# A change to a kernel

A Trainium2 kernel in raw Bass. Each change is traced through the code before it is run; then its result is given, and at the end why.

## The inputs

From the reference program:

~~~python
D_MODEL = 1024
BATCH = 1
SEQ = 256
DEPTH = 2
GRID_W = 64
CTX_LEN = 256
N_MIXERS = 2
N_HYENA = (DEPTH + N_MIXERS - 1) // N_MIXERS
N_MLSTM = DEPTH // N_MIXERS
N_SUB = 3
N_MOD = 3 * N_SUB
D_FF = 2816
NORM_EPS = 1e-6
POS_BASE = 10000.0
HY_ORDER = 2
HY_SHORT = 3
HY_EMB = 33
HY_BANDS = (HY_EMB - 1) // 2
HY_FILT_HIDDEN = 64
HY_DECAY_SLOW = -math.log(1e-2) / 1.5
HY_DECAY_FAST = -math.log(1e-2) / 0.3
ML_INNER = 2 * D_MODEL
ML_HEADS = 4
ML_HEAD_DIM = ML_INNER // ML_HEADS
ML_QKV_BLOCK = 4
ML_CONV = 3
ML_CHUNK = 64
ML_NORM_EPS = 1e-5
ML_FGATE_BIAS_LO = 3.0
ML_FGATE_BIAS_HI = 6.0
kernel_name = 'hyena_mlstm_macaron_dit'
~~~

The reference program's inputs, by name, type and shape:

~~~text
x: float32 [1, 256, 1024]
c: float32 [1, 1024]
ctx: float32 [1, 256, 1024]
c_ctx: float32 [1024]
ada_w: float32 [2, 1024, 9216]
ada_b: float32 [2, 9216]
norm_g: float32 [2, 3, 1024]
final_g: float32 [1024]
ffn_w_in: float32 [2, 2, 1024, 5632]
ffn_w_out: float32 [2, 2, 2816, 1024]
hy_w_in: float32 [1, 1024, 3072]
hy_b_in: float32 [1, 3072]
hy_conv_w: float32 [1, 3, 3072]
hy_conv_b: float32 [1, 3072]
hy_f_w1: float32 [1, 33, 64]
hy_f_b1: float32 [1, 64]
hy_f_w2: float32 [1, 64, 64]
hy_f_b2: float32 [1, 64]
hy_f_w3: float32 [1, 64, 4096]
hy_f_b3: float32 [1, 4096]
hy_f_freq: float32 [1, 2, 64]
hy_log_decay: float32 [1, 2, 2, 1024]
hy_skip: float32 [1, 2, 1024]
hy_w_out: float32 [1, 1024, 1024]
hy_b_out: float32 [1, 1024]
ml_w_up: float32 [1, 1024, 4096]
ml_conv_w: float32 [1, 3, 2048]
ml_conv_b: float32 [1, 2048]
ml_w_q: float32 [1, 512, 4, 4]
ml_w_k: float32 [1, 512, 4, 4]
ml_w_v: float32 [1, 512, 4, 4]
ml_w_gate: float32 [1, 6144, 16]
ml_b_gate: float32 [1, 16]
ml_norm_g: float32 [1, 2048]
ml_skip: float32 [1, 2048]
ml_w_down: float32 [1, 2048, 1024]
~~~

## The kernel

This version passes the check below. Parts that the changes do not touch are left out, as marked.

~~~python
import math
from contextlib import ExitStack
import numpy as np
import concourse.bass as bass
from concourse import mybir
F32 = mybir.dt.float32
F32R = mybir.dt.float32r
ALU = mybir.AluOpType
ACT = mybir.ActivationFunctionType
P = 128
D = 1024
KT = D // P
CTX = 256
LAT = 256
TOK = CTX + LAT
FF = 2816
FT = FF // P
NFI = FF // 256
# ... lines 19 to 26 left out
FILT = 64
# ... lines 28 to 34 left out
ALLC, CTXC, LATC = slice(0, TOK), slice(0, CTX), slice(CTX, TOK)
# ... lines 36 to 49 left out
def build(nc, dram):
    at, n_vec = column_places()
    with ExitStack() as ctx:
# ... lines 53 to 58 left out
        def over(name, shape, offset, dt=F32):
            return nc.alloc_sbuf_tensor_at(name, shape, dt, offset=offset)
        def sem(name):
            return ctx.enter_context(nc.semaphore(name))
        h = fixed("h", [P, KT, TOK])
        act_at = place[0]
# ... lines 65 to 73 left out
        scr_at = place[0]
# ... lines 75 to 90 left out
        def col(name, i=0, n=1):
            return vec[:, at[name] + i:at[name] + i + n]
# ... lines 93 to 96 left out
        ada_w = over("ada_w", [P, 2, D], ada_at + 8192)
        ada_prod = over("ada_prod", [P, D], scr_at + FT * TOK * 4)
        nrm = scr_at + 32768
        tn = over("tn", [P, 4, TOK], nrm)
        sq = over("sq", [P, 2, TOK], nrm + 8192)
        diag = over("diag", [P, 4, P], nrm + 12288)
        sq_sum = over("sq_sum", [P, TOK], nrm + 14336)
        w3aug = over("w3aug", [P, 2, 2, 512], scr_at)
# ... lines 105 to 117 stand in the diff
                  over("ada_in3", [P, 4, 512], kst_at + 16384)[:], over("ada_in4", [P, 4, 512], kst_at + 24576)[:]]
        kst = over("kst", [P, 2, 4, D], kst_at)
        hyp = scratch
# ... lines 121 to 123 left out
        zt = over("zt", [P, 2, 2, 512], act_at)
# ... lines 125 to 145 left out
        mask = over("mask", [P, 2, P], ada_at + 14336)
# ... lines 147 to 153 left out
        ps = ctx.enter_context(nc.psum_tensor("ps", [P, 8, 512], F32))
        s_const, s_tok, s_pos = sem("const_loaded"), sem("tokens_loaded"), sem("pos_loaded")
# ... lines 156 to 162 left out
        ada_used, ada_evac, ada_cols, ada_mods = sem("ada_used"), sem("ada_evac"), sem("ada_cols"), sem("ada_mods")
# ... lines 164 to 167 left out
        h_ready, sq_ready, ss_done, std_ready = sem("h_ready"), sem("sq_ready"), sem("ss_done"), sem("std_ready")
        rstd_ready, diag_ready, rb_ready = sem("rstd_ready"), sem("diag_ready"), sem("rb_ready")
        tn_ready, uhi_ready, u_ready = sem("tn_ready"), sem("uhi_ready"), sem("u_ready")
# ... lines 171 to 174 left out
        silu_done, mul_done = sem("silu_done"), sem("mul_done")
        in_hi, in_lo, y_done = sem("in_hi"), sem("in_lo"), sem("y_done")
        f_pe, f_act, f_dve = sem("filter_pe"), sem("filter_act"), sem("filter_dve")
# ... lines 178 to 199 left out
        OUT_BLOCKS = [G_FFN[0] + 22, G_HYOUT, G_FFN[1] + 22, G_FFN[2] + 22, G_MLDN, G_FFN[3] + 22]
        OUT_N = [NFO, 4, NFO, NFO, 8, NFO]
        NORM_BLOCKS = [0] + [g + n for g, n in zip(OUT_BLOCKS, OUT_N)]
# ... lines 203 to 209 stand in the diff
            return 6 if n else 4
        def head_bank(hd):
            return 6 if hd else 5
# ... lines 213 to 217 left out
        ROW = {s: i + 1 for i, s in enumerate(
            ("zero", "gsum0", "gsum1", "i0", "f0", "i1", "f1", "abs", "lf", "cum0", "cum1", "cum2", "cum3", "g",
             "max0", "max1", "max2", "max3", "m"))}
        PE_F = {s: i + 1 for i, s in enumerate(
# ... lines 222 to 241 stand in the diff
        block = ctx.enter_context(nc.Block())
        @block.sync
        def _(sp):
            def load_w(g, i=0):
                if g >= 2:
                    sp.wait_ge(w_lo_done, g - 1 + 2 * i)
                src = dram["w_stream"][g] if isinstance(i, int) else \
                    dram["w_stream"][bass.ds(g + 2 * i, 1)].rearrange("a p n -> (a p) n")
                sp.dma_start(w_raw[:, g % 2, :], src).then_inc(w_loaded[g % 2], 16)
# ... lines 251 to 254 left out
            sp.dma_start(fsmall[:], dram["fsmall"]).then_inc(s_mlp, 16)
            sp.dma_start(vec[:], dram["vec"]).then_inc(s_mlp, 16)
            def filter_unit(u):
                if u >= 2:
                    sp.wait_ge(f_pe, PE_F[f"taps{u - 2}_1"])
                    sp.wait_ge(f_act, ACT_F[f"window{u - 2}_1"])
                sp.dma_start(w3aug[0:FILT + 1, u % 2], dram["w3aug"][u]).then_inc(s_w3[u], 16)
                sp.dma_start(edecay[:, u % 2].rearrange("p d c -> p (d c)"),
                             dram["log_decay"][u].to_broadcast([P, 1024])).then_inc(s_decay[u], 16)
            filter_unit(0)
            sp.dma_start(dft_f[:], dram["dft_f"]).then_inc(s_fdft, 16)
# ... lines 266 to 276 stand in the diff
            sp.dma_start(dft_h[:], dram["dft_f"]).then_inc(s_dft, 16)
            sp.dma_start(dft_i[:], dram["dft_i"]).then_inc(s_dft, 16)
            load_pairs(38, 5)
            load_w(48)
            sp.wait_ge(pw_done, 8)
            for kind in range(3):
                sp.dma_start(wg4[:, kind], dram["wg4"][kind]).then_inc(s_bdt, 16)
            sp.dma_start(w4[:], dram["w4"]).then_inc(s_bdt, 16)
            load_pairs(49, 33)
            sp.wait_ge(adaw_used, 2 * ADA_TILES)
            sp.dma_start(bd[:, 0], dram["bd"][0]).then_inc(bd_loaded[0], 16)
            sp.dma_start(bd[:, 1], dram["bd"][1]).then_inc(bd_loaded[1], 16)
# ... lines 289 to 306 left out
        def _(pool):
# ... lines 308 to 343 left out
        def _(act):
# ... lines 345 to 370 left out
            def affine(n, cols):
# ... lines 372 to 375 left out
                for k in range(KT):
                    if k > 0 or cols != ALLC:
                        act.wait_ge(tn_ready, 8 * n + k + 1)
                    for c, cd in SEQS:
                        if c.start >= cols.start:
# ... lines 381 to 385 left out
                            last = act.activation(act_hi[:, k, c], tn[:, k % 4, c], ACT.Identity,
# ... lines 387 to 390 left out
            def ffn_in(f, cols, first_out):
                g0 = G_FFN[f]
                def step(p, i=0):
                    if p > 0 or f > 0:
                        act.wait_ge(mul_done, NFI * f + p + i)
                    act.wait_ge(w_used, g0 + 2 * p + 1 + 2 * i)
                    if p == 0:
                        split_w(g0 + 2)
                    act.activation(silu_g[:, :, cols], ps[:, 0:2, cols], ACT.Silu).then_inc(silu_done, 1)
                    if p > 0:
                        split_w(g0 + 2 * p + 2, i)
                    if p == NFI - 1:
                        first_out()
                    split_w(g0 + 2 * p + 3, i)
# ... lines 405 to 417 stand in the diff
                def split_in(b, i=0):
                    if b < 2:
# ... lines 420 to 428 left out
                def step(b, i=0):
                    split_w(g0 + b + 2, i)
                    if b + 2 < nb:
                        split_in(b + 2, i)
                def first():
                    split_in(0)
                    split_in(1)
                def rest():
                    loops = 0 if o == 4 else (nb - 3) // 2
                    if loops:
                        with act.Fori(0, loops) as i:
                            step(0, i)
                            step(1, i)
                    for b in range(2 * loops, nb - 1):
                        step(b)
                return first, rest
            act.wait_ge(s_mlp, 32)
            act.wait_ge(cond_zero, 1)
            act.activation(cond_pad[:, :, 0:2], col("cond", 0, 16).rearrange("p (k c) -> p k c", c=2),
# ... lines 448 to 464 stand in the diff
                if q > 0:
                    act.wait_ge(ada_cols, q)
                act.activation(ada_part[:], ps[:, 4, :], ACT.Copy).then_inc(ada_evac, 1)
            def tap_squares(u):
                act.wait_ge(f_dve, DVE_F[f"taps{u}_1"])
                if u > 0:
# ... lines 471 to 506 stand in the diff
            def hidden_tiles(cols):
                return lambda b, i: hidden[:, bass.ds(2 * b + 4 * i, 2), cols]
            def ffn(f, n, cols):
                first, rest = out_proj(n, cols, hidden_tiles(cols), lambda e, b: e.wait_ge(in_free, 2 * f + b + 1))
                ffn_in(f, cols, first)
# ... lines 512 to 518 stand in the diff
            affine(1, ALLC)
            def hy_in(j, i=0):
# ... lines 521 to 558 left out
            first, rest = out_proj(1, ALLC, lambda b, i: hyp[:, 2 * b:2 * b + 2, :],
# ... lines 560 to 692 left out
            first, rest = out_proj(4, LATC, lambda b, i: ym[:, bass.ds(2 * b + 4 * i, 2), :],
# ... lines 694 to 703 left out
        def _(dve):
# ... lines 705 to 721 left out
            def ada_bias(q):
                dve.wait_ge(ada_cols, q + 1)
                b = vec[:, bass.ds(at["ada_b"] + 4 * q, 4)].rearrange("p (a b) -> p a b", b=1)
                dve.tensor_tensor(mods[:, bass.ds(4 * q, 4), :], ps[:, 5, 0:8].rearrange("p (a b) -> p a b", b=2),
                                  b.to_broadcast([P, 4, 2]), ALU.add).then_inc(ada_mods, 1)
# ... lines 727 to 773 left out
            def scaled(n, cols, final=False):
# ... lines 775 to 778 left out
                def lo(k):
# ... lines 780 to 782 left out
                    for c, cd in SEQS:
                        if c.start >= cols.start:
                            last = dve.scalar_tensor_tensor(act_lo[:, k, c], tn[:, k % 4, c],
# ... lines 786 to 788 left out
                for k in range(KT):
# ... lines 790 to 796 left out
                    for c, cd in SEQS:
                        if c.start >= cols.start:
                            if k == 0 and c == LATC and 2 <= n <= 4:
                                dve.wait_ge(rb_ready, spreads(n) + 2)
                            last = dve.scalar_tensor_tensor(tn[:, k % 4, c], h[:, k, c], coef_a[:, n, k, cd:cd + 1],
                                                            ps[:, rb[c.start], c], ALU.mult, ALU.mult)
                            if k == 0 and c == CTXC:
                                last.then_inc(tn_half, 1)
                    last.then_inc(tn_ready, 1)
# ... lines 806 to 811 left out
            def add_squares(n, m, cols):
                dve.wait_ge(sq_ready, 8 * (n - 1) + m + 1)
                if m > 1:
# ... lines 815 to 821 stand in the diff
                    if p == NFI - 1:
                        first_out()
                    if ada:
                        ada_tile(c0 + 4 * p, i)
                        ada_tile(c0 + 4 * p + 1, i)
                    dve.wait_ge(silu_done, NFI * f + p + 1 + i)
                    dve.wait_ge(w_used, g0 + 2 * p + 2 + 2 * i)
                    dve.tensor_tensor(hidden[:, bass.ds(2 * p + 2 * i, 2), cols], silu_g[:, :, cols],
                                      ps[:, 2:4, cols], ALU.mult).then_inc(mul_done, 1)
                    split_w(g0 + 2 * p + 3, i)
                    if ada:
# ... lines 833 to 845 stand in the diff
                step(NFI - 1, 0, n_ada == NFI)
            def out_proj(o, cols):
# ... lines 848 to 859 left out
                def step(b, i=0):
                    split_w(g0 + b + 2, i)
                    if b + 2 < nb:
                        split_in(b + 2, src, i)
                def first():
                    split_in(0, src)
                    split_in(1, src)
                def rest(c0=None):
# ... lines 868 to 883 left out
                    for m in range(KT):
                        dve.wait_ge(y_done, 8 * o + m + 1)
                        for c, cd in SEQS:
                            if c.start >= cols.start:
                                last = dve.scalar_tensor_tensor(h[:, m, c], ps[:, m, c], coef_g[:, o, m, cd:cd + 1],
                                                                h[:, m, c], ALU.mult, ALU.add)
                                if m == KT - 1 and c == CTXC:
                                    last.then_inc(h_half, 1)
                        last.then_inc(h_ready, 1)
# ... lines 893 to 906 stand in the diff
            c2 = float(np.float32(np.round((two_pi - c1) * 2 ** 22) / 2 ** 22))
            c3 = float(np.float32(two_pi - c1 - c2))
            pi32 = float(np.nextafter(np.float32(math.pi), np.float32(0)))
            magic = 1.5 * 2 ** 23
            X, N = fmlp[0:FILT, 0, :], fmlp[0:FILT, 1, :]
            for stage in range(2):
                n = DVE_F[f"arg{stage}_0"] - 1
                dve.wait_ge(f_pe, PE_F[f"mlp{stage}"])
                bias = col("f_b1" if stage == 0 else "f_b2")[0:FILT]
                dve.tensor_scalar(X, ps[0:FILT, 2, 0:256], bias, col("f_freq", stage)[0:FILT],
                                  ALU.add, ALU.mult).then_inc(f_dve, 1)
                dve.wait_ge(f_dve, n + 1)
                dve.tensor_scalar(N, X, 1.0 / two_pi, magic, ALU.mult, ALU.add).then_inc(f_dve, 1)
                dve.wait_ge(f_dve, n + 2)
                dve.tensor_scalar(N, N, magic, None, ALU.subtract).then_inc(f_dve, 1)
                dve.wait_ge(f_dve, n + 3)
                dve.scalar_tensor_tensor(X, N, -c1, X, ALU.mult, ALU.add).then_inc(f_dve, 1)
                dve.wait_ge(f_dve, n + 4)
                dve.scalar_tensor_tensor(X, N, -c2, X, ALU.mult, ALU.add).then_inc(f_dve, 1)
                dve.wait_ge(f_dve, n + 5)
                dve.scalar_tensor_tensor(X, N, -c3, X, ALU.mult, ALU.add).then_inc(f_dve, 1)
                dve.wait_ge(f_dve, n + 6)
# ... lines 929 to 938 stand in the diff
                if u > 0:
                    dve.wait_ge(f_pe, PE_F[f"re{u - 1}"])
                k = fk3 if u == 3 else fk
                dve.tensor_tensor(fsd[:, 1], k[:, 0], k[:, 1], ALU.subtract).then_inc(f_dve, 1)
                dve.tensor_tensor(fsd[:, 0], k[:, 0], k[:, 1], ALU.add).then_inc(f_dve, 1)
            def spectrum_out(u, part):
                dve.wait_ge(f_act, ACT_F[f"{('re', 'im')[part]}{u}"])
                even = ps[:, spectrum_banks(u, part)[0], :]
                k = kst[:, u // 2, 2 * part:2 * part + 2, u % 2 * 512:u % 2 * 512 + 512]
                dve.tensor_tensor(k[:, 0], even, k[:, 1], ALU.add)
                dve.tensor_tensor(k[:, 1], even, k[:, 1], ALU.subtract).then_inc(f_dve, 1)
            def add_taps(u):
                dve.wait_ge(f_act, ACT_F[f"squares{u}"])
                q = fsq3 if u == 3 else fsq
                dve.tensor_tensor(q[:, 0], q[:, 0], q[:, 1], ALU.add).then_inc(f_dve, 1)
                dve.wait_ge(f_dve, DVE_F[f"half{u}"])
                dve.tensor_tensor(q[:, 0, 0], q[:, 0, 0], q[:, 0, 1], ALU.add).then_inc(f_dve, 1)
# ... lines 956 to 993 stand in the diff
                dve.tensor_tensor(col("hy_skip", 0, 16), col("hy_skip", 0, 16), rn, ALU.mult).then_inc(f_dve, 1)
                dve.reciprocal(rn, rn).then_inc(f_dve, 1)
                dve.wait_ge(f_dve, DVE_F["rstd"])
                for first in (at["hy_conv_w"], at["hy_conv_w"] + 24, at["hy_conv_w"] + 48, at["hy_conv_b"]):
# ... lines 998 to 1004 stand in the diff
            def conv(dst, t, w0, wn, b0, tile, i, per, step_sem):
                def c(first):
                    return vec[:, bass.ds(first + tile + per * i, 1)]
                n = 3 * tile + 3 * per * i
                dve.tensor_scalar(dst, pad[:, t, :, 1:257], c(w0 + wn), c(b0), ALU.mult, ALU.add).then_inc(step_sem, 1)
                dve.wait_ge(step_sem, n + 1)
                dve.scalar_tensor_tensor(dst, pad[:, t, :, 0:256], c(w0), dst, ALU.mult, ALU.add).then_inc(step_sem, 1)
                dve.wait_ge(step_sem, n + 2)
                dve.scalar_tensor_tensor(dst, pad[:, t, :, 2:258], c(w0 + 2 * wn), dst,
                                         ALU.mult, ALU.add).then_inc(step_sem, 1)
# ... lines 1015 to 1098 left out
            first, rest = out_proj(1, ALLC)
# ... lines 1100 to 1109 left out
            def gate_weights():
# ... lines 1111 to 1116 left out
                for kind in range(3):
                    ins = dve.tensor_tensor(wg4[:, kind, :, 0:2], wg4[:, kind, :, 0:2], wg4[:, kind, :, 2:4], ALU.add)
                ins.then_inc(comb_step, 1)
                dve.wait_ge(comb_step, 2)
                for kind in range(3):
                    ins = dve.tensor_tensor(wg4[:, kind, :, 0], wg4[:, kind, :, 0], wg4[:, kind, :, 1], ALU.add)
                ins.then_inc(comb_step, 1)
# ... lines 1124 to 1130 stand in the diff
            dve.memset(gsum[:], 0.0).then_inc(pad_zero, 1)
            for j in range(8):
                for t in range(2):
# ... lines 1134 to 1203 left out
            def gate_heads(g, halves):
                dve.wait_ge(z_evac, 8)
                for half in halves:
                    c0 = 8 * g + 4 * half
# ... lines 1208 to 1249 left out
            first, rest = out_proj(4, LATC)
# ... lines 1251 to 1261 left out
        def _(pe):
            def keep_warm(bank, n):
                for _ in range(n):
                    mm = pe.matmul(ps[0:32, bank, 0:256], cond_pad[:, 0, :],
                                   cond_pad[:].rearrange("p k c -> p (k c)"), start=True, stop=True)
                return mm
# ... lines 1268 to 1285 left out
            def in_pair(g, cols, norm_n):
# ... lines 1287 to 1289 left out
                def high(k, x, first):
                    for t in range(2):
                        pe.matmul(ps[:, t, x], wh[0][:, k, c[t]], act_hi[:, k, x], start=first, stop=False,
                                  skip_group_check=True)
                        pe.matmul(ps[:, t, x], wl[0][:, k, c[t]], act_hi[:, k, x], start=False, stop=False,
                                  skip_group_check=True)
                    for t in range(2):
                        pe.matmul(ps[:, 2 + t, x], wh[1][:, k, c[t]], act_hi[:, k, x], start=first, stop=False,
                                  skip_group_check=True)
                def low(k):
                    pe.wait_ge(u_ready, 8 * norm_n + k + 1)
                    for t in range(2):
                        mm = pe.matmul(ps[:, t, cols], wh[0][:, k, c[t]], act_lo[:, k, cols], start=False, stop=k == KT - 1,
                                       skip_group_check=True)
# ... lines 1304 to 1323 left out
                for t in range(2):
                    for k in range(KT):
                        pe.matmul(ps[:, 2 + t, cols], wh[1][:, k, c[t]], act_lo[:, k, cols], start=False, stop=False,
                                  skip_group_check=True)
# ... lines 1328 to 1333 left out
            def ada_half(q, s):
                if s == 0 and (not isinstance(q, int) or q > 0):
                    pe.wait_ge(ada_evac, q)
                j = 2 * q + s
                pe.wait_ge(ada_loaded[j % 5], 16 * (j // 5 + 1))
                for k in range(4):
                    mm = pe.matmul(ps[32 * k:32 * k + 32, 4, :], cond_pad[:, 4 * s + k, :], ada_in[j % 5][:, k, :],
                                   start=s == 0, stop=s == 1)
                mm.then_inc(ada_used, 1)
            def ada_pair(q):
                ada_half(q, 0)
                ada_half(q, 1)
            def ada_turn(q):
                pe.wait_ge(ada_evac, q + 1)
                if not isinstance(q, int) or q > 0:
                    pe.wait_ge(ada_mods, q)
                for t in range(4):
                    mm = pe.matmul(ps[:, 5, 2 * t:2 * t + 2], ada_part[:, t * P:t * P + P], col("cond_sel", 0, 2),
                                   start=True, stop=True)
                mm.then_inc(ada_cols, 1)
            def square_sums(n, cols):
# ... lines 1355 to 1358 left out
                for t in range(w):
                    if w == 4 and t == 0:
                        pe.wait_ge(sq_half, n)
                    elif t == w - 2:
                        pe.wait_ge(sq_ready, 8 * n)
                    column(t, sq[:, 1], True)
                pe.wait_ge(sq_added, 6 * n)
# ... lines 1366 to 1378 stand in the diff
                if 2 <= n <= 4:
                    pe.matmul(ps[:, rb_bank(n), CTXC], ones[:], diag[:, 0:2, :], start=True, stop=True).then_inc(rb_ready, 1)
                    pe.wait_ge(diag_ready, spreads(n) + 2)
                    pe.matmul(ps[:, 4, LATC], ones[:], diag[:, 2:4, :], start=True, stop=True).then_inc(rb_ready, 1)
                else:
                    pe.matmul(ps[:, rb_bank(n), cols], ones[:], diag[:, 0:w, :], start=True, stop=True).then_inc(rb_ready, 1)
            def skip_rows(u):
                if u == 0:
                    pe.wait_ge(f_dve, DVE_F["skip"])
# ... lines 1388 to 1399 left out
            def chain(n, cols):
# ... lines 1401 to 1412 left out
                else:
                    keep_warm(7, 2)
# ... lines 1415 to 1417 left out
                else:
                    keep_warm(7, 1 if 2 <= n <= 4 else 2)
            def ffn_in(f, n, cols):
# ... lines 1421 to 1440 stand in the diff
                f = {0: 0, 2: 1, 3: 2, 5: 3}.get(o)
                if o == 0:
                    pe.wait_ge(f_act, ACT_F["std"])
                def operands(b):
                    s, sw = b % 2, (g0 + b) % 2
                    wh = w_hi[:, sw, :].rearrange("p (k c) -> p k c", c=D)
                    wl = w_lo[:, sw, :].rearrange("p (k c) -> p k c", c=D)
                    return lambda k, m: ((wh[:, k, m * P:m * P + P], wl[:, k, m * P:m * P + P]),
                                         (act_hi[:, 2 * s + k, cols], act_lo[:, 2 * s + k, cols]))
                def step(b, i=0):
                    pe.wait_ge(w_lo_done, g0 + b + 1 + 2 * i)
                    pe.wait_ge(in_lo, IN_BEFORE[o] + b + 1 + 2 * i)
                    ops = operands(b)
                    order = range(KT)
                    if b == 0:
                        order = {1: (2, 3, 4, 5, 6, 7, 0, 1), 4: (6, 7, 0, 1, 2, 3, 4, 5)}.get(
                            o, (4, 5, 6, 7, 0, 1, 2, 3))
                    turns = [(k, m) for k in range(2) for m in order] if o != 4 or b else \
                        [(k, m) for m in order for k in range(2)]
                    for k, m in turns:
                        if b == 0 and k == 0:
                            if o == 1 and m == 0:
                                pe.wait_ge(z_done, 8)
                            elif o == 4 and m == 6:
                                pe.wait_ge(pv_evac, 8)
                            elif o == 4 and 2 <= m <= 5:
                                if m == 2:
                                    between()
                                pe.wait_ge(ym_step, 2 * m + 6)
                            elif f is not None and m == 0:
                                pe.wait_ge(mul_done, NFI * (f + 1))
                        w, x = ops(k, m)
                        mm = product(ps[:, m, cols], w, x, b == 0 and k == 0, False)
                    mm.then_inc(w_used, 1)
# ... lines 1475 to 1495 left out
            pe.matmul(ps[0:FILT, 2, 0:256], fsmall[0:EMB, 0:FILT], fsmall[0:EMB, FILT:FILT + 256],
                      start=True, stop=True).then_inc(f_pe, 1)
            keep_warm(7, 8)
            pe.wait_ge(f_act, ACT_F["sin0"])
            pe.matmul(ps[0:FILT, 2, 0:256], fsmall[0:FILT, FILT + 256:FILT + 320], fmlp[0:FILT, 2, :],
                      start=True, stop=True).then_inc(f_pe, 1)
# ... lines 1502 to 1514 stand in the diff
                pe.wait_ge(f_dve, DVE_F[("sum", "diff")[part] + str(u)])
                if u == 0:
                    pe.wait_ge(s_fdft, 16)
                for t in range(2):
                    mm = pe.matmul(ps[:, spectrum_banks(u, part)[t], :], dft_f[:, part, t, :], fsd[:, part, t], start=True, stop=True)
                mm.then_inc(f_pe, 1)
            def sums(u):
                pe.wait_ge(f_dve, DVE_F[f"all{u}"])
                for ct in range(4):
                    c = 16 + 4 * u + ct
# ... lines 1525 to 1549 stand in the diff
                if j >= 2:
                    pe.wait_ge(pad_ready, 2 * j - 2 + 4 * i)
                in_block(G_HYIN + j, i, 2 * (j % 2), ALLC)
            in_pair(G_HYIN, ALLC, 1)
            skip_rows(3)
            with pe.Fori(0, 4) as i:
# ... lines 1556 to 1638 left out
            def qkv(j):
# ... lines 1640 to 1652 left out
                for t in range(2):
                    tile = 2 * j + t
                    for kind, x in enumerate((xc_head[:, tile % HT, :], pad[:, t, :, 1:257])):
                        g = 64 * t + 32 * kind
                        pe.matmul(ps[g:g + 16, 7, :], w_comb[:, tile, kind, :], x, start=j == 0, stop=j == 7,
                                  skip_group_check=True)
# ... lines 1659 to 1768 left out
def constants():
# ... lines 1770 to 1778 left out
    back = np.stack([np.cos(theta.T), -np.sin(theta.T)]) / n
    mirror = back[:, ::-1][:, :P] * np.array([1.0, -1.0])[:, None, None]
    inv = np.stack([back[:, :P], mirror], axis=1).transpose(2, 0, 1, 3)
    feats = feats.reshape(P, 2, -1).transpose(1, 0, 2).reshape(n, -1)
    quarter = D // 4
    omega = (1.0 / (f(10000.0) ** (np.arange(quarter, dtype=f) / f(quarter)))).astype(f)
    rows = LAT // 64
# ... lines 1786 to 1797 stand in the diff
            ml_norm_g, ml_skip, ml_w_down):
    f = np.float32
    const = constants()
    at, n_vec = column_places()
    def in_blocks(w):
        return w.reshape(KT, P, -1, 256).transpose(2, 1, 0, 3).reshape(-1, P, BLK)
# ... lines 1804 to 1862 left out
    tokens = np.concatenate([np.asarray(ctx)[0], np.asarray(x)[0]]).T.reshape(KT, P, TOK).transpose(1, 0, 2)
# ... lines 1864 to 1882 left out
def kernel(**inputs):
# ... lines 1884 to 1887 left out
    dram = {k: nc.dram_tensor(k + "_dram", a.shape, mybir.dt.from_np(a.dtype), kind="ExternalInput").ap()
            for k, a in arrays.items()}
    dram["out"] = nc.dram_tensor("out_dram", (P, KT, LAT), F32, kind="ExternalOutput").ap()
# ... lines 1891 to 1894 left out
~~~

## The check

Each version is built for the chip and then run in the instruction-level simulator with its race detector on. The run must end, and the outputs must be finite and agree with the reference within bounds. A version can fail by a data race, a semaphore race, a deadlock, NaN or inf, wrong values, a read of memory that it has not written, or a refusal by the build. The simulator fills memory that was never written with NaN and refuses most reads of bytes that still belong to an earlier tile.

## Change 1, to the kernel above

~~~diff
--- before.py
+++ after.py
@@ -105,13 +105,15 @@
         edecay = over("edecay", [P, 2, 2, 512], scr_at + 8192)
         fsd = over("fsd", [P, 2, 2, 512], scr_at + 16384)
         dft_f = over("dft_f", [P, 2, 2, P], scr_at + 24576)
-        pos = over("pos", [P, KT, LAT], scr_at + 32768)
+        pos = over("pos", [P, 272], scr_at + 26624)
+        fsin = over("fsin", [P, 256], scr_at + 28672)
         window = over("window", [P, 2, 2, 512], w_lo_at + 4 * BLK)
-        fmlp = over("fmlp", [P, 4, 256], act_at)
+        window3 = over("window3", [P, 2, 2, 512], scr_at + 8192)
+        fmlp = over("fmlp", [P, 3, 256], act_at)
         fk = over("fk", [P, 2, 2, 512], act_at + 4096)
         hsq = over("hsq", [P, 3, 2, TOK], act_at + 12288)
         fsq = over("fsq", [P, 2, 2, 512], act_at + 24576)
-        fk3 = over("fk3", [P, 2, 2, 512], scr_at)
+        fk3 = over("fk3", [P, 2, 2, 512], scr_at + 32768)
         fsq3 = over("fsq3", [P, 2, 2, 512], scr_at + 8192)
         fsmall = over("fsmall", [P, 384], tmp_at)
         ada_in = [ada_raw[:, 0], ada_raw[:, 1], over("ada_in2", [P, 4, 512], w_hi_at + 4 * BLK)[:],
@@ -203,7 +205,9 @@
         def ss_col(n, t, w):
             return ps[:, t:t + w, 0] if n else ps[:, 0, t:t + w]
         def spectrum_banks(u, part):
-            return ((6, 7), (4, 0) if u == 3 else (2, 3))[part]
+            return (6, 7) if u == 3 or (part == 1) == (u == 2) else (2, 3)
+        def tap_bank(u, t):
+            return 6 if u == 3 else 2 * t
         def spreads(n):
             return n + max(0, min(n, 5) - 2)
         def rb_bank(n):
@@ -222,20 +226,20 @@
             ["mlp0", "mlp1", "taps0_0", "taps0_1",
              "taps1_0", "im0", "re0", "taps1_1", "sums0",
              "taps2_0", "im1", "re1", "taps2_1", "sums1",
-             "taps3_0", "im2", "re2", "taps3_1", "sums2",
-             "sums3", "im3", "re3"])}
+             "im2", "re2", "taps3_0", "sums2",
+             "taps3_1", "sums3", "im3", "re3"])}
         ACT_F = {s: i + 1 for i, s in enumerate(
-            ["sin0", "sin1", "decay0", "window0_0", "window0_1", "decay1",
-             "squares0", "window1_0", "im0", "window1_1", "re0",
-             "squares1", "decay2", "window2_0", "im1", "window2_1", "re1",
-             "squares2", "decay3", "window3_0", "im2", "window3_1", "re2", "hsq0", "hsq1", "hsq2",
-             "hsq3", "squares3", "im3", "re3", "std"])}
+            ["sin0", "decay0", "window0_0", "window0_1", "sin1",
+             "decay1", "window1_0", "squares0", "im0", "window1_1", "re0",
+             "decay2", "window2_0", "squares1", "im1", "window2_1", "re1", "hsq0", "hsq1",
+             "decay3", "window3_0", "squares2", "hsq2", "im2", "hsq3", "re2", "window3_1",
+             "squares3", "im3", "re3", "std"])}
         DVE_F = {s: i + 1 for i, s in enumerate(
             ["ones_row"] + [f"arg{g}_{k}" for g in range(2) for k in range(7)]
             + ["taps0_0", "taps0_1", "diff0", "sum0", "half0", "all0", "im0",
                "taps1_0", "re0", "taps1_1", "diff1", "sum1", "half1", "all1", "im1",
-               "taps2_0", "re1", "taps2_1", "diff2", "sum2", "half2", "all2", "im2",
-               "taps3_0", "hadd0", "hadd1", "re2", "taps3_1", "diff3", "sum3", "half3", "all3", "im3",
+               "taps2_0", "re1", "taps2_1", "diff2", "sum2", "half2", "all2", "hadd0", "im2",
+               "hadd1", "re2", "taps3_0", "taps3_1", "diff3", "sum3", "half3", "all3", "im3",
                "re3", "skip", "rstd", "folded"])}
         A_STEPS = 9
         R = slice(0, HEADS)
@@ -266,11 +270,11 @@
             filter_unit(1)
             sp.dma_start(ones[:], dram["ones"]).then_inc(s_const, 16)
             sp.dma_start(ident[:], dram["ident"]).then_inc(s_const, 16)
+            sp.dma_start(pos[:], dram["pos"]).then_inc(s_pos, 16)
+            sp.dma_start(h[:], dram["tokens"]).then_inc(s_tok, 16)
             filter_unit(2)
-            sp.dma_start(h[:], dram["tokens"]).then_inc(s_tok, 16)
-            sp.dma_start(pos[:], dram["pos"]).then_inc(s_pos, 16)
+            load_w(0)
             filter_unit(3)
-            load_w(0)
             load_w(1)
             load_pairs(2, 18)
             sp.wait_ge(adaw_used, 2 * ADA_FFN)
@@ -405,13 +409,18 @@
                 if f > 0:
                     act.activation(col("warm"), col("one"), ACT.Silu)
                 step(0)
+                p0 = 1
                 if f == 0:
+                    tap_squares(3)
+                    step(1)
                     spectrum_odd(3, 1)
+                    step(2)
                     spectrum_odd(3, 0)
                     act.activation(rnorm[:].rearrange("p o c -> p (o c)"), ps[:, 5, 16:32], ACT.Sqrt,
                                    bias=col("eps_filt")).then_inc(f_act, 1)
-                with act.Fori(0, NFI - 2) as i:
-                    step(1, i)
+                    p0 = 3
+                with act.Fori(0, NFI - 1 - p0) as i:
+                    step(p0, i)
                 step(NFI - 1)
             def out_proj(o, cols, src, first_ready):
                 g0, nb = OUT_BLOCKS[o], OUT_N[o]
@@ -448,17 +457,21 @@
                            ACT.Silu).then_inc(cond_ready, 1)
             def sine(stage):
                 act.wait_ge(f_dve, DVE_F[f"arg{stage}_6"])
-                act.activation(fmlp[0:FILT, 2 + stage, :], fmlp[0:FILT, 0, :], ACT.Sin).then_inc(f_act, 1)
+                act.activation(fsin[0:FILT] if stage else fmlp[0:FILT, 2, :], fmlp[0:FILT, 0, :],
+                               ACT.Sin).then_inc(f_act, 1)
             def decay(u):
                 act.wait_ge(s_decay[u], 16)
                 e = edecay[:, u % 2]
                 act.activation(e, e, ACT.Exp).then_inc(f_act, 1)
             def windows(u, t):
                 act.wait_ge(f_act, ACT_F[f"decay{u}"])
-                if u > 0:
-                    act.wait_ge(f_dve, DVE_F[f"taps{u - 1}_1"])
+                if 0 < u < 3:
+                    act.wait_ge(f_dve, DVE_F[f"taps{u - 1}_{t}"])
+                elif u == 3:
+                    act.wait_ge(f_act, ACT_F["window2_1" if t == 0 else "window3_0"])
                 for dr in range(2):
-                    last = act.activation(window[:, dr, t], edecay[:, u % 2, dr], ACT.Exp, scale=col("neg_t", t))
+                    last = act.activation(window3[:, t, dr] if u == 3 else window[:, dr, t], edecay[:, u % 2, dr],
+                                          ACT.Exp, scale=col("neg_t", t))
                 last.then_inc(f_act, 1)
             def ada_copy(q):
                 act.wait_ge(ada_used, 2 * q + 2)
@@ -471,36 +484,44 @@
                     act.wait_ge(f_pe, PE_F[f"sums{u - 1}"])
                 act.activation((fsq3 if u == 3 else fsq)[:], (fk3 if u == 3 else fk)[:], ACT.Square).then_inc(f_act, 1)
             def token_squares(b):
-                act.wait_ge(h_ready, 2 * b + 2)
+                act.wait_ge(h_ready, 4 * (b // 2) + 4)
                 act.activation(sq[:] if b == 3 else hsq[:, b], h[:, 2 * b:2 * b + 2, :], ACT.Square).then_inc(f_act, 1)
             def spectrum_odd(u, part):
                 act.wait_ge(f_pe, PE_F[f"{('re', 'im')[part]}{u}"])
                 act.activation(kst[:, u // 2, 2 * part + 1, u % 2 * 512:u % 2 * 512 + 512], ps[:, spectrum_banks(u, part)[1], :],
                                ACT.Copy).then_inc(f_act, 1)
             sine(0)
-            sine(1)
             decay(0)
             windows(0, 0)
             windows(0, 1)
+            sine(1)
             decay(1)
-            for u in range(3):
-                tap_squares(u)
-                if u > 0:
-                    decay(u + 1)
-                windows(u + 1, 0)
-                if u == 2:
-                    ada_copy(2)
-                spectrum_odd(u, 1)
-                windows(u + 1, 1)
-                spectrum_odd(u, 0)
-                if u < 2:
-                    ada_copy(u)
-            act.activation(col("warm"), col("one"), ACT.Sqrt)
+            windows(1, 0)
+            tap_squares(0)
+            ada_copy(0)
+            spectrum_odd(0, 1)
+            windows(1, 1)
+            spectrum_odd(0, 0)
+            decay(2)
+            windows(2, 0)
+            tap_squares(1)
+            ada_copy(1)
+            spectrum_odd(1, 1)
+            windows(2, 1)
+            spectrum_odd(1, 0)
             token_squares(0)
             token_squares(1)
+            decay(3)
+            windows(3, 0)
+            tap_squares(2)
+            ada_copy(2)
             token_squares(2)
+            spectrum_odd(2, 1)
             token_squares(3)
+            spectrum_odd(2, 0)
             split_w(0)
+            windows(3, 1)
+            act.activation(col("warm"), col("one"), ACT.Sqrt)
             ada_copy(3)
             root(0, ALLC)
             split_w(1)
@@ -512,7 +533,6 @@
                 rest()
                 squares(n + 1, cols)
             affine(0, ALLC)
-            tap_squares(3)
             act.wait_ge(cond_loaded, 16)
             act.activation(cond_bc[:], cond_bc[:], ACT.Silu).then_inc(cond_rows, 1)
             ffn(0, 0, ALLC)
@@ -815,7 +835,7 @@
                     dve.wait_ge(sq_added, 6 * (n - 1) + m - 1)
                 dve.tensor_tensor(sq_sum[:, cols], sq[:, 0, cols] if m == 1 else sq_sum[:, cols],
                                   sq[:, m % 2, cols], ALU.add).then_inc(sq_added, 1)
-            def ffn_in(f, cols, first_out, c0=0, n_ada=0, between=None):
+            def ffn_in(f, cols, first_out, c0=0, n_ada=0, between=()):
                 g0 = G_FFN[f]
                 def step(p, i=0, ada=False):
                     split_w(g0 + 2 * p + 2, i)
@@ -833,13 +853,17 @@
                         ada_tile(c0 + 4 * p + 2, i)
                         ada_tile(c0 + 4 * p + 3, i)
                 step(0, 0, n_ada > 0)
-                if between:
-                    between()
+                p0 = 1
+                for stage in between:
+                    stage()
+                    if stage is not between[-1]:
+                        step(p0, 0, p0 < n_ada)
+                        p0 += 1
                 inner = min(n_ada, NFI - 1)
-                if inner > 1:
-                    with dve.Fori(0, inner - 1) as i:
-                        step(1, i, True)
-                first = max(inner, 1)
+                if inner > p0:
+                    with dve.Fori(0, inner - p0) as i:
+                        step(p0, i, True)
+                first = max(inner, p0)
                 if first < NFI - 1:
                     with dve.Fori(0, NFI - 1 - first) as i:
                         step(first, i)
@@ -893,14 +917,14 @@
                         if m >= 2:
                             add_squares(o + 1, m - 1, cols)
                 return first, rest
-            def ffn(f, n, cols, c0=0, n_ada=0, between=None):
+            def ffn(f, n, cols, c0=0, n_ada=0, between=()):
                 first, rest = out_proj(n, cols)
                 if n_ada:
                     dve.wait_ge(cond_rows, 1)
                 ffn_in(f, cols, first, c0, n_ada, between)
                 rest(c0 + 4 * NFI if n_ada == NFI else None)
             dve.memset(cond_pad[:], 0.0).then_inc(cond_zero, 1)
-            dve.memset(fmlp[FILT:FILT + 1, 3, :], 1.0).then_inc(f_dve, 1)
+            dve.memset(fsin[FILT:FILT + 1], 1.0).then_inc(f_dve, 1)
             dve.wait_ge(s_mlp, 32)
             two_pi = 2 * math.pi
             c1 = 6.28125
@@ -929,10 +953,11 @@
                 dve.tensor_scalar(X, X, pi32, -pi32, ALU.min, ALU.max).then_inc(f_dve, 1)
             def taps(u, t):
                 dve.wait_ge(f_act, ACT_F[f"window{u}_{t}"])
-                dve.wait_ge(f_pe, PE_F[f"taps{u}_{1 if u == 3 else t}"])
+                dve.wait_ge(f_pe, PE_F[f"taps{u}_{t}"])
                 k = fk3 if u == 3 else fk
-                dve.tensor_tensor(k[:, 0, t], ps[:, 2 * t, :], window[:, 0, t], ALU.mult)
-                dve.scalar_tensor_tensor(k[:, 1, t], ps[:, 2 * t + 1, :], col("tap_mask", t), window[:, 1, t],
+                win = [window3[:, t, dr] if u == 3 else window[:, dr, t] for dr in range(2)]
+                dve.tensor_tensor(k[:, 0, t], ps[:, tap_bank(u, t), :], win[0], ALU.mult)
+                dve.scalar_tensor_tensor(k[:, 1, t], ps[:, tap_bank(u, t) + 1, :], col("tap_mask", t), win[1],
                                          ALU.mult, ALU.mult).then_inc(f_dve, 1)
             def sum_diff(u):
                 dve.wait_ge(f_dve, DVE_F[f"taps{u}_1"])
@@ -956,38 +981,54 @@
             def add_token_squares(b):
                 dve.wait_ge(f_act, ACT_F[f"hsq{b}"])
                 dve.tensor_tensor(hsq[:, b - 1], hsq[:, b - 1], sq[:] if b == 3 else hsq[:, b], ALU.add).then_inc(f_dve, 1)
+            def add_positions(half):
+                x = h[:, 4 * half:4 * half + 4, LATC].rearrange("p k (r c) -> p k r c", c=64)
+                if half == 0:
+                    dve.wait_ge(s_tok, 16)
+                    dve.wait_ge(s_pos, 16)
+                    y = pos[:, 0:16].rearrange("p (k r a) -> p k r a", k=4, a=1)
+                else:
+                    y = pos[:, 16:272].rearrange("p (k a c) -> p k a c", k=4, a=1)
+                dve.tensor_tensor(x, x, y.to_broadcast([P, 4, 4, 64]), ALU.add).then_inc(h_ready, 4)
             taps(0, 0)
             taps(0, 1)
-            for u in range(3):
-                sum_diff(u)
-                if u > 0:
-                    ada_bias(u - 1)
-                add_taps(u)
-                spectrum_out(u, 1)
-                if u == 2:
-                    dve.wait_ge(s_tok, 16)
-                    dve.wait_ge(s_pos, 16)
-                    for m in range(KT):
-                        dve.tensor_tensor(h[:, m, LATC], h[:, m, LATC], pos[:, m, :], ALU.add).then_inc(h_ready, 1)
-                taps(u + 1, 0)
-                if u == 2:
-                    add_token_squares(1)
-                    add_token_squares(3)
-                spectrum_out(u, 0)
-                if u < 2:
-                    taps(u + 1, 1)
+            sum_diff(0)
+            add_taps(0)
+            spectrum_out(0, 1)
+            taps(1, 0)
+            spectrum_out(0, 0)
+            taps(1, 1)
+            sum_diff(1)
+            ada_bias(0)
+            add_positions(0)
+            add_taps(1)
+            spectrum_out(1, 1)
+            taps(2, 0)
+            spectrum_out(1, 0)
+            taps(2, 1)
+            sum_diff(2)
+            ada_bias(1)
+            add_positions(1)
+            add_taps(2)
+            add_token_squares(1)
+            spectrum_out(2, 1)
             ada_bias(2)
+            add_token_squares(3)
             split_w(0)
+            spectrum_out(2, 0)
             rms_diag(0, ALLC)
             ada_bias(3)
             scales(0)
-            taps(3, 1)
             scaled(0, ALLC)
             split_w(1)
-            sum_diff(3)
-            add_taps(3)
+            taps(3, 0)
+            def last_unit():
+                taps(3, 1)
+                sum_diff(3)
+                add_taps(3)
+            def last_spectrum():
+                spectrum_out(3, 1)
             def fold_filter_norm():
-                spectrum_out(3, 1)
                 spectrum_out(3, 0)
                 dve.wait_ge(f_act, ACT_F["std"])
                 rn = rnorm[:].rearrange("p o c -> p (o c)")
@@ -998,7 +1039,7 @@
                     w = vec[:, first + 8:first + 24]
                     last = dve.tensor_tensor(w, w, rn, ALU.mult)
                 last.then_inc(f_dve, 1)
-            ffn(0, 0, ALLC, c0=0, n_ada=NFI, between=fold_filter_norm)
+            ffn(0, 0, ALLC, c0=0, n_ada=NFI, between=(last_unit, last_spectrum, fold_filter_norm))
             norm(1, ALLC)
             split_w(G_HYIN + 1)
             dve.memset(pad[:], 0.0).then_inc(pad_zero, 1)
@@ -1124,7 +1165,7 @@
                 dve.wait_ge(comb_step, 3)
                 dve.tensor_tensor(w_comb[:, :, 0], wg4[:, 0, :, 0], wg4[:, 1, :, 0], ALU.add)
                 dve.tensor_copy(w_comb[:, :, 1], wg4[:, 2, :, 0]).then_inc(comb_step, 1)
-            ffn(2, 3, ALLC, c0=104, n_ada=6, between=gate_weights)
+            ffn(2, 3, ALLC, c0=104, n_ada=6, between=(gate_weights,))
             norm(4, ALLC)
             split_w(G_MLUP + 1)
             dve.memset(pad[:], 0.0).then_inc(pad_zero, 1)
@@ -1366,13 +1407,15 @@
                 for t in range(w):
                     mm = column(t, sq_sum, False)
                 mm.then_inc(ss_done, 1)
-            def token_square_sums():
-                pe.wait_ge(f_dve, DVE_F["hadd1"])
+            def token_square_sums(half):
+                pe.wait_ge(f_dve, DVE_F[f"hadd{half}"])
                 for t in range(4):
-                    for i in range(4):
-                        mm = pe.matmul(ss_col(0, t, 1), hsq[:, i // 2 * 2, i % 2, t * P:t * P + P], col("mean_w"),
-                                       start=i == 0, stop=i == 3)
-                mm.then_inc(ss_done, 1)
+                    for i in range(2):
+                        mm = pe.matmul(ss_col(0, t, 1), hsq[:, 2 * half, i, t * P:t * P + P], col("mean_w"),
+                                       start=half == 0 and t == 0 and i == 0, stop=half == 1 and i == 1,
+                                       skip_group_check=True)
+                if half == 1:
+                    mm.then_inc(ss_done, 1)
             def rms_rows(n, cols):
                 w = (cols.stop - cols.start) // P
                 pe.wait_ge(diag_ready, spreads(n) + 1)
@@ -1421,20 +1464,23 @@
                 g0 = G_FFN[f]
                 def step(p, i=0):
                     pe.wait_ge(silu_done, NFI * f + p + i)
-                    if p == 1 and f == 0:
-                        pe.wait_ge(f_act, ACT_F["im3"])
                     in_block(g0 + 2 * p, i, 0, cols)
                     pe.wait_ge(mul_done, NFI * f + p + i)
                     in_block(g0 + 2 * p + 1, i, 2, cols, frees=p == NFI - 1)
                 in_pair(g0, cols, n)
+                p0 = 1
                 if f == 0:
+                    taps(3, 1)
+                    step(1)
                     pe.wait_ge(ada_mods, 4)
                     sums(3)
-                    pe.wait_ge(silu_done, 1)
                     spectrum(3, 1)
+                    step(2)
+                    pe.wait_ge(f_dve, DVE_F["im3"])
                     spectrum(3, 0)
-                with pe.Fori(0, NFI - 2) as i:
-                    step(1, i)
+                    p0 = 3
+                with pe.Fori(0, NFI - 1 - p0) as i:
+                    step(p0, i)
                 step(NFI - 1)
             def out_proj(o, cols, between=None):
                 g0, nb = OUT_BLOCKS[o], OUT_N[o]
@@ -1502,13 +1548,15 @@
             def taps(u, t):
                 if u == 0:
                     pe.wait_ge(f_act, ACT_F["sin1"])
+                elif u == 3:
+                    pe.wait_ge(f_dve, DVE_F["im2" if t == 0 else "taps3_0"])
                 elif t == 0:
                     pe.wait_ge(f_dve, DVE_F[f"taps{u - 1}_0"])
                 else:
                     pe.wait_ge(f_dve, DVE_F[f"im{u - 1}"])
                 pe.wait_ge(s_w3[u], 16)
                 for dr in range(2):
-                    mm = pe.matmul(ps[:, 2 * t + dr, :], fmlp[0:FILT + 1, 3, t * P:t * P + P],
+                    mm = pe.matmul(ps[:, tap_bank(u, t) + dr, :], fsin[0:FILT + 1, t * P:t * P + P],
                                    w3aug[0:FILT + 1, u % 2, dr], start=True, stop=True)
                 mm.then_inc(f_pe, 1)
             def spectrum(u, part):
@@ -1525,25 +1573,29 @@
                     mm = pe.matmul(ps[:, 5, c:c + 1], (fsq3 if u == 3 else fsq)[:, 0, 0, ct * P:ct * P + P], col("one"),
                                    start=True, stop=True)
                 mm.then_inc(f_pe, 1)
-            keep_warm(7, 8)
+            keep_warm(7, 5)
+            ada_half(0, 0)
             taps(0, 0)
             taps(0, 1)
+            ada_half(0, 1)
             for u in range(3):
-                taps(u + 1, 0)
+                if u < 2:
+                    taps(u + 1, 0)
                 spectrum(u, 1)
                 spectrum(u, 0)
-                taps(u + 1, 1)
+                ada_turn(u)
                 if u < 2:
-                    ada_pair(u)
-                sums(u)
-                ada_turn(u)
-                if u > 0:
-                    ada_pair(u + 1)
-            token_square_sums()
+                    taps(u + 1, 1)
+                    sums(u)
+                ada_pair(u + 1)
+            token_square_sums(0)
+            taps(3, 0)
+            token_square_sums(1)
             ada_turn(3)
+            sums(2)
             pe.wait_ge(s_const, 32)
             rms_rows(0, ALLC)
-            keep_warm(7, 3)
+            keep_warm(3, 2)
             ffn_in(0, 0, ALLC)
             out_proj(0, ALLC)
             def hy_in(j, i=0):
@@ -1786,12 +1838,12 @@
     ang_r, ang_c = np.arange(rows, dtype=f)[:, None] * omega, np.arange(64, dtype=f)[:, None] * omega
     row_emb = np.concatenate([np.sin(ang_r), np.cos(ang_r)], axis=-1)
     col_emb = np.concatenate([np.sin(ang_c), np.cos(ang_c)], axis=-1)
-    emb = np.concatenate([np.broadcast_to(row_emb[:, None, :], (rows, 64, D // 2)),
-                          np.broadcast_to(col_emb[None, :, :], (rows, 64, D // 2))], axis=-1).reshape(LAT, D)
+    pos = np.concatenate([x.astype(f).T.reshape(4, P, -1).transpose(1, 0, 2).reshape(P, -1) for x in (row_emb, col_emb)],
+                         axis=1)
     j, s = np.arange(P)[:, None], np.arange(P)[None, :]
     mask = np.stack([s <= j, s >= j], axis=1).astype(f)
     return {"t_norm": t_norm, "feats": feats, "dft_f": fwd.astype(f), "dft_i": inv.astype(f),
-            "pos": emb.astype(f).T.reshape(KT, P, LAT).transpose(1, 0, 2), "mask": mask}
+            "pos": pos, "mask": mask}
 def lay_out(x, c, ctx, c_ctx, ada_w, ada_b, norm_g, final_g, ffn_w_in, ffn_w_out, hy_w_in, hy_b_in, hy_conv_w,
             hy_conv_b, hy_f_w1, hy_f_b1, hy_f_w2, hy_f_b2, hy_f_w3, hy_f_b3, hy_f_freq, hy_log_decay, hy_skip,
             hy_w_out, hy_b_out, ml_w_up, ml_conv_w, ml_conv_b, ml_w_q, ml_w_k, ml_w_v, ml_w_gate, ml_b_gate,
~~~

### Trace

1. Hunks in order.
   - Buffers: `pos` shrinks to [P,272] at scr+26624. `fsin` is new at scr+28672, and `window3` is new at scr+8192. `fmlp` has 3 rows. `fk3` moves to scr+32768, which is `tn`.
   - Banks: `spectrum_banks` and `tap_bank` are redefined.
   - The `PE_F`, `ACT_F` and `DVE_F` lists are reordered.
   - SP order: pos and tokens go before `filter_unit(2)`.
   - ACT: `ffn_in` peels steps 1 and 2; sine, windows and the main sequence are reordered.
   - DVE: `between` becomes a tuple; `add_positions` is added; the main sequence is unrolled.
   - PE: token sums are split into halves, steps 1 and 2 are peeled, `ada_turn(u)` goes before `sums(u)`, and `keep_warm(3,2)` is used.
   - Host: `pos` holds row and column parts.

2. Do the name lists match the issue order? PE issues taps0_0, taps0_1, taps1_0, im0, re0, taps1_1, sums0, then the same for u=1, then im2, re2, taps3_0, sums2, taps3_1, sums3, im3, re3. This equals `PE_F`. ACT ends hsq0, hsq1, decay3, window3_0, squares2, hsq2, im2, hsq3, re2, window3_1, squares3, im3, re3, std, equal to `ACT_F`. DVE gives all2, hadd0, im2, hadd1, re2, taps3_0, equal to `DVE_F`. The counts agree.

3. Banks of taps and spectra. For u=0 and 1, part 1 uses (2,3) and part 0 uses (6,7). For u=2 they swap, and u=3 uses (6,7) for both. `taps(1,1)` into 2,3 waits for DVE im0, which itself waits for ACT im0, so both readers are done. `spectrum(2,1)` into 6,7 waits for diff2, behind re1 on DVE. `taps(3,0)` into 6,7 waits for im2, and `taps(3,1)` waits for taps3_0. `spectrum(3,1)` waits for diff3, and `spectrum(3,0)` waits for im3. `keep_warm(3,2)` follows `rms_rows(0)`, whose diag comes after DVE re2, which waited for ACT's read of bank 3. These are ordered.

4. Split token sums, bank 0. Only half 0, t=0, i=0 starts. The Trainium skill's PSUM page says that start clears the bits of the whole bank, so columns 1 to 3 overwrite at i=0 and add afterwards. Half 1 then adds to all four. `taps(3,0)` between them uses bank 6/7, and `hadd0` stands after taps2_0 read bank 0. Sound.

5. Overlays in scratch. `window3[:,0]` is bytes 8192 to 12288, the edecay slot of u=2; `windows(3,0)` waits for window2_1. `window3[:,1]` is written in place over edecay slot 1 after window3_0. `fsq3` over it waits for taps3_1. Does `fk3` overwrite live `tn`? DVE writes it after `scaled(0)`, whose low parts combine `tn` with ACT's `act_hi`. The exact wait is left out, but a low part needs the finished high part. The offset of `ada_prod`, scr+22·512·4, suggests that `hidden` starts at scr: step 0 would write 0 to 4096, while u=3 weights sit at 4096 to 8192. Step 1 comes after DVE waited for taps3_1. Step 2 (8192 to 12288) follows `last_spectrum`, after im3 and hence sums3. Step 4 onto fsd follows re3.

6. `add_positions`: x is [P,4,4,64]; y is [P,4,4,1] or [P,4,1,64] broadcast. The host gives 4·4 plus 4·64 = 272 columns. The `then_inc(h_ready, 4)` gives 4 then 8; `token_squares` waits 4, 4, 8, 8. Legal shapes, and the total of 8 is kept. One increment of 4 from a compute engine is unusual, but nothing printed refuses it.

7. The peeled loops. For FFN 0, DVE runs step 0, `last_unit`, step 1, `last_spectrum`, step 2, fold, then 10−3 = 7 trips of `step(3,i)`, covering 3 to 9, then step 10. ACT and PE also have 7. PE's `sums(3)` needs all3, which DVE issues before step 1, and ACT's `tap_squares(3)` precedes its step 1. PE im3 precedes `step(2)`, so no cycle. `(gate_weights,)` keeps p0=1 and 5 trips.

8. Bank 5. `ada_turn(q)` writes columns 0 to 7, `ada_bias(q)` on DVE reads `ps[:, 5, 0:8]`, and `sums(u)` writes columns 16 and up of the same bank. Formerly PE issued `sums(u)`, then `ada_turn(u)`, so `ada_cols` covered the sums. Now it is `ada_turn(0)`, `taps(1,1)`, `sums(0)`. Does anything place `sums(0)` before or after `ada_bias(0)`? `sums(0)` waits only for all0, which DVE posted before im0. `ada_bias(0)` follows `taps(1,1)` and `sum_diff(1)`, whose printed waits reach PE taps1_1 and re0, both ahead of sums0, and it waits for `ada_cols` 1. So neither side waits for the other. `ada_turn(1)` waits for `ada_mods` 1, but it stands after `sums(0)`.

9. The other units. `sums(1)` against `ada_bias(1)` has the same form. `ada_bias(2)` is safe: `ada_turn(3)` waits for `ada_mods` 3 before `sums(2)`. `sums(2)` then directly follows `ada_turn(3)`, and `ada_bias(3)` needs only `ada_cols` 4 and the earlier rms chain, so it is unordered too. `sums(3)` has `pe.wait_ge(ada_mods, 4)`.

10. Is a different column enough protection? The skill's PSUM page says a TensorE write and a VectorE read in one bank and quadrant collide even at disjoint columns. Both cover all 128 partitions. In likely timing the short sums end before DVE finishes its taps multiplications, so an actual overlap is not certain; the ordering is nevertheless missing.

11. The remaining places close. The forecast is a PSUM bank conflict in bank 5 between `sums(0)` and `ada_bias(0)`, with the later pairs alike. The doubt is whether the detector judges by ordering at bank level or by bytes and real overlap.

Verdict before the run: it fails with a data race (chance of passing: 45 in 100).

### Result

The version failed with a data race.

~~~text
PsumBankConflict: PSUM bank conflict (core 0): DVE READ(ps) and the earlier PE WRITE(ps) both use PSUM bank 5, partitions 0-31, and nothing orders them: the earlier instruction is PE instruction #44 and engine DVE is only synchronized with PE instructions through #40.
Prior Instruction I-4527 :  PE Matmult out=[dt.float32@ps_set+2579:[[4096, 128], [1, 1]]] in=[dt.float32@vec_57_set+472:[[492, 128], [1, 1]], dt.float32@fsq_86_set+384:[[2048, 128], [1, 128]]] start_tensor_calc=True stop_tensor_calc=True tile_size=(128, 128) tile_position=(0, 0)  update:S[filter_pe]++1
Current Instruction I-1923 : DVE TensorTensor wait:S[ada_cols]>=1 out=[dt.float32@mods_58_set:[[288, 128], [1, 8]]] in=[dt.float32@ps_set+2560:[[4096, 128], [1, 8]], dt.float32@vec_57_set+296:[[492, 128], [1, 4], [0, 2]]] op=AluOpType.add  update:S[ada_mods]++1
~~~

## Trying a fix

Steps 8 and 9 found it: I-4527, PE instruction #44, is a matmul of `sums(0)`; I-1923 is `ada_bias(0)`, synchronized with PE only through #40. Each early `sums` must wait for the bias read, as `sums(3)` does, which keeps the new order.

~~~diff
--- before.py
+++ after.py
@@ -1587,4 +1587,5 @@
                 if u < 2:
                     taps(u + 1, 1)
+                    pe.wait_ge(ada_mods, u + 1)
                     sums(u)
                 ada_pair(u + 1)
@@ -1593,4 +1594,5 @@
             token_square_sums(1)
             ada_turn(3)
+            pe.wait_ge(ada_mods, 4)
             sums(2)
             pe.wait_ge(s_const, 32)
~~~

The waits put `sums(0)`, `sums(1)` and `sums(2)` after `ada_bias(0)`, `ada_bias(1)` and `ada_bias(3)`; each following turn is already ordered. A deadlock is unlikely: the first two biases need only PE work issued before their sums, and `ada_bias(3)` likely needs `ss_done`, also posted earlier, while `rms_rows` comes later. No count changes. The main risk is a second race among the new overlays, hidden by the early stop. Chance of passing: 77 in 100.

The patched version failed with a data race.

~~~text
RaceCondition: Single-core race (core 0)
WRITE(fk3_87) without proper synchronization with prior op READ(tn_71) which is DVE instruction #93, but this WRITE is only synchronized with DVE instructions through #92.
Prior Instruction I-2020 : DVE TensorScalarPtr wait:S[uhi_ready]>=7 out=[dt.float32r@act_lo_51_set+3072:[[4096, 128], [1, 256]]] in=[dt.float32@tn_71_set+1024:[[2048, 128], [1, 256]], dt.float32@mods_58_set+12:[[288, 128], [1, 1]], dt.float32@act_hi_50_set+3072:[[4096, 128], [1, 256]]] op0=AluOpType.add reverse0=False op1=AluOpType.subtract reverse1=False apply_transpose=False is_tensor_scalar_addr=False is_scalar_tensor_tensor=True is_tensor_tensor_scan=False negate_second_output=False 
[cut]
~~~

### A second try, on top of the first

The bank 5 conflict is gone; a fault that it hid now shows. In the message, cut at its end, DVE #93, I-2020, is the low part of `scaled(0)`: element 1024 of `tn` is slot 2, and `act_lo` offset 3072 is k = 6. The change put `fk3` at `scr_at + 32768`, exactly `tn`. `taps(3, 0)` writes `k[:, 0, 0]` and `k[:, 1, 0]`, slots 0 and 2, but DVE has synchronized only through #92. Step 5 relied on program order, which the check does not accept here. `taps(3, 1)` covers slots 1 and 3. PE awaits `u_ready` at `8 * norm_n + k + 1` before using each low part, so the low parts likely post it. A wait for 8 before `taps(3, 0)` covers all slots.

~~~diff
--- before.py
+++ after.py
@@ -1022,4 +1022,5 @@
             scaled(0, ALLC)
             split_w(1)
+            dve.wait_ge(u_ready, 8)
             taps(3, 0)
             def last_unit():
~~~

Norm 0 should bring `u_ready` to 8, all from DVE instructions already issued, so the wait completes and orders every `tn` read before both tap writes. Later increments follow it. The reuse of scratch by `hidden` appears ordered through `taps3_1`, `im3` and `re3`. The remaining risk is another overlay or same-engine hazard in parts left out, or a value error not reached so far. Chance of passing: 77 in 100.

The patched version passed the check.

The run confirms that the three `ada_mods` waits and the `u_ready` wait together pass; it was not run on a chip. The patch cures both faults and keeps `ada_turn(u)` ahead of `sums(u)`. It gives up the overlap of those sums with the bias reads, and `rms_rows(0)`, behind `sums(2)`, now waits for `ada_bias(3)` too. That `u_ready` counts the low parts was a guess at left-out lines; no run tested the waits for `sums(1)` and `sums(2)` alone.

## Why change 1 failed

The deciding rule for the first fault, from the message and the Trainium skill's PSUM page: engines must be ordered per bank and quadrant, not per column. In the kernel before the change `sums(u)` stood before `ada_turn(u)` for u = 0, 1 and 2, and the later increment of `ada_cols` covered it.

The second fault has its rule from the second message: a DVE write over bytes that an earlier DVE instruction read through another tensor needs a completed wait or an explicit drain, and program order was not accepted. The Trainium skill's VectorE page states, for a read after a write on this engine, that program order alone is not safe. The pair here is a write after a read, and no run shows what a chip would do with it. Before the change `fk3` stood at `scr_at`, away from `tn`, so no such wait was needed for it.

By the PSUM page a chip raises `PSUM_COLLISION` and mostly returns wrong data to the reader when the accesses overlap, disjoint columns included; whether they would overlap here is not run.

The trace in hindsight. The forecast was right, and step 8 decided it, naming the reported pair and the missing order. The result settles the doubt in step 11: missing order at bank level suffices, without shared bytes. The further pairs in step 9, `sums(1)` with `ada_bias(1)` and `sums(2)` with `ada_bias(3)`, are in no message; the patched version orders both. Step 5 asked the right question about `fk3` over `tn`, but its answer, resting on a left-out wait, did not hold: the wait that it describes orders the low part behind ACT's high part, not the later write behind the low part's read. Step 11's statement that the remaining places close is therefore false. Step 10's guess that the sums end early remains not run.

To carry over. When PE matmuls move past the instruction whose semaphore used to cover them, list every other engine's access to the same PSUM bank and quadrant, other columns included, and find the wait that still orders each. When a buffer moves onto another, find the wait that covers the old buffer's last use, even on the same engine.
